# A change to a kernel

A Trainium2 kernel in Tile. Each change is traced through the code before it is run; then its result is given, and at the end why.

## The inputs

From the reference program:

~~~python
D_MODEL = 1024
BATCH = 1
SEQ = 512
DEPTH = 1
GRID_W = 64
CTX_LEN = 256
HEAD_DIM = 64
ATTN_HEADS = 8
ATTN_KV_HEADS = 2
GQA_GROUP = ATTN_HEADS // ATTN_KV_HEADS
RET_HEADS = 8
ATTN_WIDTH = ATTN_HEADS * HEAD_DIM
KV_WIDTH = ATTN_KV_HEADS * HEAD_DIM
RET_WIDTH = RET_HEADS * HEAD_DIM
MIX_WIDTH = ATTN_WIDTH + RET_WIDTH
IN_PROJ_WIDTH = ATTN_WIDTH + 2 * KV_WIDTH + 4 * RET_WIDTH
SPLITS = (ATTN_WIDTH, ATTN_WIDTH + KV_WIDTH, ATTN_WIDTH + 2 * KV_WIDTH,
          ATTN_WIDTH + 2 * KV_WIDTH + RET_WIDTH, ATTN_WIDTH + 2 * KV_WIDTH + 2 * RET_WIDTH,
          ATTN_WIDTH + 2 * KV_WIDTH + 3 * RET_WIDTH)
FFN_HIDDEN = -(-8 * D_MODEL // (3 * 256)) * 256
N_MOD = 6
QBLOCK = 128
RET_CHUNK = 128
ROPE_BASE = 10000.0
ATTN_SCALE = HEAD_DIM ** -0.5
EPS = 1e-6
N_MIXERS = 2
N_HY_LAYERS = (DEPTH + N_MIXERS - 1) // N_MIXERS
N_ML_LAYERS = DEPTH // N_MIXERS
SHORT_W = 3
HY_EMB_BANDS = 16
HY_EMB_DIM = 1 + 2 * HY_EMB_BANDS
HY_FILTER_WIDTH = 64
ML_HEADS = 4
def setup_inputs(seed=0):
    out = dict(first_inputs(seed))
    for name, value in second_inputs(seed + 1).items():
        if name != "x":
            out[name + "_2"] = value
    return out
def setup_inputs(seed=0):
    import zlib
    import numpy as np
    out = dict(_drawn_inputs(seed))
    spreads = {}
    factors = {'g_post_mix': 3.685,
     'g_pre_ffn': 2.929,
     'g_post_ffn': 3.753,
     'q_norm_g': 8.0,
     'k_norm_g': 8.0,
     'mod_b_2': 3.708,
     'norm_g_2': 8.0,
     'final_g_2': 19.845,
     'hy_b_in_2': 8.0,
     'hy_sc_b_2': 8.0,
     'hy_f_b1_2': 8.0,
     'hy_f_b2_2': 8.0,
     'hy_f_b3_2': 7.363,
     'hy_freq_2': 8.0,
     'hy_b_out_2': 200.0,
     'ffn_conv_b_2': 58.98}
    for name, (base, spread) in spreads.items():
        noise = np.random.default_rng([zlib.crc32(name.encode()), seed]).standard_normal(out[name].shape)
        drawn = base * np.exp(spread * noise) if base else spread * noise
        out[name] = jnp.asarray(drawn.astype(out[name].dtype))
    for name, factor in factors.items():
        out[name] = (out[name] * factor).astype(out[name].dtype)
    return out
~~~

## The kernel

This version passes the check below. Parts that the changes do not touch are left out, as marked.

~~~python
import math
from contextlib import ExitStack
import numpy as np
import concourse.bass as bass
from concourse import mybir
from concourse.masks import make_identity
F32 = mybir.dt.float32
F32R = mybir.dt.float32r
AF = mybir.ActivationFunctionType
ALU = mybir.AluOpType
AX = mybir.AxisListType
PSUM = bass.MemoryType.PSUM
DRAM = bass.MemoryType.DRAM
D = 1024
N = 512
NCTX = 256
KD = 8
# ... lines 18 to 25 stand in the diff
NT2 = 10
PARTS1 = ((0, 6), (6, 11))
PARTS2 = ((0, 6), (6, 11))
def build(ctx, tc, d):
    nc = tc.nc
    V, A, G, PE = nc.vector, nc.scalar, nc.gpsimd, nc.tensor
    uid = [0]
    def nm(s):
        uid[0] += 1
        return f"{s}_{uid[0]}"
    const = ctx.enter_context(tc.tile_pool(name="const", bufs=1))
    tmp = ctx.enter_context(tc.tile_pool(name="tmp", bufs=2))
    dram = ctx.enter_context(tc.tile_pool(name="dram", bufs=1, space=DRAM))
    psp = ctx.enter_context(tc.tile_pool(name="psp", bufs=2, space=PSUM))
    def t4(shape, dt=F32):
        return tmp.tile(shape, dt, tag="t4", name=nm("t4"), bufs=NT4)
    def t2(shape, dt=F32):
        return tmp.tile(shape, dt, tag="t2", name=nm("t2"), bufs=NT2)
    def sm(shape, dt=F32):
        return tmp.tile(shape, dt, tag="sm", name=nm("sm"), bufs=12)
# ... lines 46 to 62 stand in the diff
        ops = ([(a, c) for a, b, c, e in pairs] + [(a, e) for a, b, c, e in pairs]
               + [(b, c) for a, b, c, e in pairs])
        for i, (l, r) in enumerate(ops):
            PE.matmul(ps, l, r, start=start and i == 0, stop=stop and i == len(ops) - 1)
    def bcl(a, n):
        return a.rearrange("p (m o) -> p m o", o=1).to_broadcast([a.shape[0], a.shape[1], n])
    def hchunks(n):
        his, los = [], []
        for _ in range(n):
            a = t4([128, 2, 512], F32R)
            his.append(a[:, 0])
            los.append(a[:, 1])
        return his, los
    ident = const.tile([128, 128], F32, name="ident")
    make_identity(nc, ident)
    mhalf = const.tile([128, 8], F32, name="mhalf")
    G.memset(mhalf, -0.5)
# ... lines 80 to 108 stand in the diff
        return t
    vrows = t2([128, 4, 128])
    nc.sync.dma_start(out=vrows, in_=d["p_rows"].rearrange("(b p) e -> p b e", p=128))
    cols = const.tile([128, 512], F32, name="cols")
    pcol = pb()
    for b in range(4):
        PE.transpose(pcol[:, 128 * b:128 * b + 128], vrows[:, b], ident)
# ... lines 116 to 121 stand in the diff
    V.tensor_copy(selr, ident[:, 0:128:32].rearrange("p (a o) -> p a o", o=1).to_broadcast([128, 4, 128]))
    cm = const.tile([128, 2, 8, 32], F32, name="cm")
    V.memset(cm, 0.0)
    csl = const.tile([128, 24], F32, name="csl")
    A.activation(csl, cols[:, 0:24], AF.Silu)
    V.tensor_copy(cm[:, 0, :, 0], csl[:, 0:8])
    V.tensor_copy(cm[:, 0, :, 1], csl[:, 8:16])
    V.tensor_copy(cm[:, 1, :, 0], csl[:, 16:24])
    modc = const.tile([128, 2, 48], F32, name="modc")
    modcc = const.tile([128, 16], F32, name="modcc")
    mrow = {}
    def mod_round(blk, r):
# ... lines 134 to 144 stand in the diff
                PE.matmul(ps[32 * g:32 * g + 32], cm[:, blk, k], raws[g // 2][:, 512 * (g % 2):512 * (g % 2) + 512],
                          start=k == 0, stop=False, tile_position=(0, 32 * g))
            yield
        for g in range(4):
            PE.matmul(ps[32 * g:32 * g + 32], sel12[:, 4 * r + g], br, start=False, stop=True,
# ... lines 150 to 156 stand in the diff
        V.tensor_copy(modc[:, blk, 16 * r:16 * r + 16].rearrange("p (g q) -> p g q", g=4), src[:, :, :, 0])
        if blk == 0 and r == 0:
            V.tensor_copy(modcc.rearrange("p (g q) -> p g q", g=4), src[:, :, :, 1])
        mrow[blk, r] = ms
        yield
    def make_gate(blk, r, g0, gpost):
        dst = t4([128, 1024])
        for h in range(2):
            pg = pb()
            PE.matmul(pg, selr[:, g0 + h], mrow[blk, r], start=True, stop=True)
            o = slice(512 * h, 512 * h + 512)
            if gpost is None:
                A.activation(dst[:, o], pg, AF.Copy)
            else:
                V.tensor_tensor(dst[:, o], pg, gpost[:, o], op=ALU.mult)
        return dst
# ... lines 173 to 203 stand in the diff
    FCN = {2: 4, 3: 5}
    FS = [6, 7, 8, 9]
    FSN = {2: 10, 3: 11}
    def fwd_terms(part, name):
        base, neg = (FC, FCN) if part == 0 else (FS, FSN)
# ... lines 209 to 273 stand in the diff
    def fillers1():
        yield from mod_round(0, 1)
        yield from mod_round(0, 2)
        make_scale(2, modc[:, 0, 32:40], "g_pre_ffn")
    def fillers2():
        for r in range(3):
            yield from mod_round(1, r)
        make_scale(3, modc[:, 1, 8:16], "norm_g", 0)
        make_scale(4, modc[:, 1, 32:40], "norm_g", 8)
    filler = [fillers1(), fillers2()]
    def fill(i, n=1):
        for _ in range(n):
            next(filler[i], None)
# ... lines 287 to 301 stand in the diff
            for c0 in range(0, 8, 2):
                ps = pb()
                for c in range(c0, c0 + 2):
                    for u in range(2):
                        p0 = 256 * (c - c0) + 128 * u
                        PE.transpose(ps[:, p0:p0 + 128], self.xh[t - 1 + u][:, 128 * c:128 * c + 128], ident)
                hf = t2([128, 512])
                for c in range(c0, c0 + 2):
                    pc = ps[:, 256 * (c - c0):256 * (c - c0) + 256]
# ... lines 311 to 329 stand in the diff
    nc.sync.dma_start(out=pbc, in_=d["p_bcast"].partition_broadcast(128))
    qkg = pbc[:, 0:128].rearrange("p (a e) -> p a e", a=2)
    ropeg = t4([128, 2, 2, 4, 64])
    for s in range(2):
        for e in range(2):
            G.tensor_tensor(ropeg[:, s, e], rope[:, e],
                            qkg[:, s].rearrange("p (o e) -> p o e", o=1).to_broadcast([128, 4, 64]), op=ALU.mult)
    rpos = const.tile([128, 4], F32, name="rpos")
    nc.sync.dma_start(out=rpos, in_=d["k_rpos"])
    lg = const.tile([128, 2, 8], F32, name="lg")
    A.activation(lg, pbc[:, 128:144].rearrange("p (a e) -> p a e", a=2), AF.Exp)
    V.tensor_scalar(lg, lg, -1.0, None, op0=ALU.mult)
    qdec = const.tile([128, 8, 2], F32, name="qdec")
    kdec = const.tile([128, 8, 2], F32, name="kdec")
    for i in range(2):
        A.activation(qdec[:, :, i], lg[:, i], AF.Exp, scale=rpos[:, i:i + 1])
        A.activation(kdec[:, :, i], lg[:, i], AF.Exp, scale=rpos[:, 2 + i:3 + i])
    V.tensor_scalar(kdec, kdec, 0.125, None, op0=ALU.mult)
# ... lines 348 to 350 left out
        A.activation(cdec[s], lg[s, i], AF.Exp, scale=128.0)
# ... lines 352 to 361 left out
    def proj(c0, w, toks):
        out = {}
        big = [pa2(), pa2()]
        for t in toks:
            out[t] = pb() if t in ("c0", "c1") else big[t // 2][:, t % 2]
        ks = 1024 // w
        for k0 in range(0, 8, ks):
            wh, wl = wload(win[:, k0:k0 + ks, c0:c0 + w], [128, ks, w])
            for t in toks:
                xh, xl, u = (c_hi, c_lo, int(t[1])) if t in ("c0", "c1") else (h_hi, h_lo, t)
                s = slice(128 * u, 128 * u + 128)
                mm3(out[t][:, :w], [(xh[k0 + k][:, s], xl[k0 + k][:, s], wh[:, k], wl[:, k]) for k in range(ks)],
                    start=k0 == 0, stop=k0 + ks == 8)
        return out
    def rope_apply(out, src, cosb, sinb, nh):
        s3 = src.rearrange("p (h e) -> p h e", h=nh)
        bc = lambda a: a.rearrange("p (o e) -> p o e", o=1).to_broadcast([128, nh, 64])
        a = t2([128, nh, 64])
        b = t2([128, nh, 64])
        V.tensor_tensor(a, s3, bc(cosb), op=ALU.mult)
        V.tensor_tensor(b, s3, bc(sinb), op=ALU.mult)
        G.tensor_tensor(out[:, :, 0:32], a[:, :, 0:32], b[:, :, 32:64], op=ALU.subtract)
        G.tensor_tensor(out[:, :, 32:64], b[:, :, 0:32], a[:, :, 32:64], op=ALU.add)
    def T4(dst, src_of, eng=None):
        pt = pb()
        for c in range(4):
            PE.transpose(pt[:, 128 * c:128 * c + 128], src_of(c), ident)
        A.activation(dst, pt.rearrange("p (c e) -> p c e", c=4), AF.Copy)
    ALLT = ["c0", "c1", 0, 1, 2, 3]
    vr = [t4([128, 2, 512]) for _ in range(2)]
    vrc = t4([128, 2, 512])
    vch = lambda k: vrc[:, int(k[1])] if k in ("c0", "c1") else vr[k // 2][:, k % 2]
    pv = proj(1792, 512, ALLT)
    for t in ALLT:
        A.activation(vch(t), pv[t], AF.Copy)
    kT = [t4([128, 4, 256]) for _ in range(2)]
    st = [t4([128, 2, 512]) for _ in range(2)]
    stn = lambda n: st[n // 2][:, n % 2]
    pk = proj(1280, 512, ["c0", "c1", 0, 3, 1, 2])
    kfb = {}
    cur = [None]
    def state_step(s, cf, cb):
        ps = pb()
        for h in range(8):
            for i, c in ((0, cf), (1, cb)):
                PE.matmul(ps[64 * i:64 * i + 64, 64 * h:64 * h + 64], kfb[c][:, h, i], vch(c)[:, 64 * h:64 * h + 64],
                          start=True, stop=True, tile_position=(0, 64 * i))
# ... lines 409 to 439 left out
    pq = proj(768, 512, [0, 1, 2, 3])
    qn, qT, qfT = {}, {}, {}
    for t in range(4):
        qn_ = t2([128, 8, 64])
# ... lines 444 to 450 left out
        for hh in range(2):
# ... lines 452 to 460 left out
    def r_score(t):
        am = t4([128, 8, 128])
        for hh in range(2):
            pt = pb()
            for c in range(4):
                p0 = 64 * hh
                PE.matmul(pt[:, 128 * c:128 * c + 128], kT[t // 2][p0:p0 + 64, c, 128 * (t % 2):128 * (t % 2) + 128],
                          qT[t][p0:p0 + 64, c], start=True, stop=True)
            V.tensor_tensor(am[:, hh:8:2], pt.rearrange("p (c e) -> p c e", c=4), mask[:, hh:8:2], op=ALU.mult)
        ams[t] = am
    def r_out(t):
        po = pb()
        for h in range(8):
            s = slice(64 * h, 64 * h + 64)
            PE.matmul(po[:, s], ams[t][:, h], vr[t // 2][:, t % 2, s], start=True, stop=False)
            PE.matmul(po[:, s], qfT[t][:, h], stn(t)[:, s], start=False, stop=True)
        o3 = po.rearrange("p (h e) -> p h e", h=8)
        mu = sm([128, 3, 8])
        V.tensor_reduce(mu[:, 0], o3, axis=AX.X, op=ALU.add)
        V.tensor_scalar(mu[:, 0], mu[:, 0], 1.0 / 64, None, op0=ALU.mult)
        oc = t2([128, 8, 64])
        V.tensor_tensor(oc, o3, bcl(mu[:, 0], 64), op=ALU.subtract)
        sq = t2([128, 8, 64])
        A.activation(sq, oc, AF.Square, scale=0.125)
        V.tensor_reduce(mu[:, 1], sq, axis=AX.X, op=ALU.add)
        rstd(mu[:, 2], mu[:, 1])
        sg = sgate[t // 2][:, t % 2]
        G.tensor_tensor(oc, oc, bcl(mu[:, 2], 64), op=ALU.mult)
        V.tensor_tensor(sg, sg, oc.rearrange("p h e -> p (h e)"), op=ALU.mult)
    def r_trans(t):
        sg = sgate[t // 2][:, t % 2]
        pt = pb()
        for c in range(4):
            PE.transpose(pt[:, 128 * c:128 * c + 128], sg[:, 128 * c:128 * c + 128], ident)
        hl = rhl[t]
# ... lines 496 to 513 stand in the diff
        A.activation(sq, ps[:, 0:128], AF.Square, scale=0.125)
        V.tensor_reduce(ss[:, 0], sq.rearrange("p (h e) -> p h e", h=2), axis=AX.X, op=ALU.add)
        rstd(ss[:, 1], ss[:, 0])
        kn = t2([128, 2, 64])
        if t < 2:
            V.tensor_tensor(kn, ps[:, 0:128].rearrange("p (h e) -> p h e", h=2),
                            qkg[:, 1].rearrange("p (o e) -> p o e", o=1).to_broadcast([128, 2, 64]), op=ALU.mult)
# ... lines 521 to 523 left out
        V.tensor_tensor(kf, kn, bcl(ss[:, 1], 64), op=ALU.mult)
        kk = t2([128, 2, 2, 2, 64], F32R)
        A.activation(kk[:, :, 0], kf.rearrange("p h (o e) -> p h o e", o=1).to_broadcast([128, 2, 2, 64]), AF.Copy)
        for i in range(2):
            V.tensor_tensor(kk[:, :, 1, i], kf, f(kk[:, :, 0, 0]), op=ALU.subtract)
        pt = pb()
        for g in range(2):
            for l in range(2):
                o = 256 * g + 128 * l
                PE.transpose(pt[:, o:o + 128], f(kk[:, g, l]).rearrange("p i e -> p (i e)"), ident)
        for g in range(2):
            A.activation(akT[g][t // 3][:, :, 128 * (t % 3):128 * (t % 3) + 128],
                         pt[:, 256 * g:256 * g + 256].rearrange("p (l e) -> p l e", l=2), AF.Copy)
        vps = ps[:, 128:256].rearrange("p (h e) -> p h e", h=2)
# ... lines 538 to 547 stand in the diff
        V.tensor_reduce(ss[:, 0], sq.rearrange("p (h e) -> p h e", h=8), axis=AX.X, op=ALU.add)
        rstd(ss[:, 1], ss[:, 0])
        qn_ = t2([128, 8, 64])
        rope_apply(qn_, ps, ropeg[:, 0, 0, t], ropeg[:, 0, 1, t], 8)
        qf = t2([128, 8, 64])
        V.tensor_tensor(qf, qn_, bcl(ss[:, 1], 64), op=ALU.mult)
        qs = t4([128, 8, 128], F32R)
        A.activation(qs[:, :, 0:64], qf, AF.Copy)
        V.tensor_tensor(qs[:, :, 64:128], qf, f(qs[:, :, 0:64]), op=ALU.subtract)
        for hh in range(2):
            pt = pb()
            for c in range(4):
                PE.transpose(pt[:, 128 * c:128 * c + 128], f(qs[:, 4 * hh + c]), ident)
# ... lines 561 to 566 stand in the diff
        return t
    m_hi, m_lo = hchunks(4)
    att = {}
    steps = [(h, qh, u) for h in range(8) for qh in range(2) for u in range(2)]
    pns, pTs = {}, {}
    def a_score(h, qh, u):
        g, t = h // 4, 2 * qh + u
        s2 = pa2()
        for kh in range(2):
            for l in range(2):
                PE.matmul(s2[:, kh, 0:384], aqT[h // 2][:, h % 2, 128 * t:128 * t + 128], akT[g][kh][:, l],
                          start=l == 0, stop=l == 1)
        mx = sm([128, 4])
        V.tensor_reduce(mx[:, 0:1], s2[:, :, 0:384], axis=AX.XY, op=ALU.max)
        V.tensor_scalar(mx[:, 1:2], mx[:, 0:1], -0.125, None, op0=ALU.mult)
        pn = t4([128, 2, 384])
        A.activation(pn, s2[:, :, 0:384], AF.Exp, bias=mx[:, 1:2], scale=0.125, accum_out=mx[:, 2:3])
# ... lines 584 to 586 left out
    def a_trans(h, qh, u):
# ... lines 588 to 591 left out
        for kh in range(2):
            pt = pb()
# ... lines 594 to 599 left out
    def a_out(h, qh):
# ... lines 601 to 605 left out
        for i in range(2):
            for kc in range(6):
                PE.matmul(po, av[kc // 3][:, kc % 3, h // 4], pT[kc // 3][i][:, kc % 3], start=n == 0, stop=n == 11)
                n += 1
        lo = t2([64, 256])
        A.activation(lo, po[64:128], AF.Copy)
        V.tensor_tensor(att[h // 2][64 * (h % 2):64 * (h % 2) + 64, 256 * qh:256 * qh + 256], po[0:64], lo, op=ALU.add)
        if h % 2 == 1 and qh == 1:
            split(m_hi[h // 2], m_lo[h // 2], att.pop(h // 2))
    LAG = 2
    for i in range(len(steps) + LAG + 1):
# ... lines 617 to 619 left out
            a_trans(*steps[i - LAG])
        if i - LAG - 1 >= 0 and steps[i - LAG - 1][2] == 1:
            a_out(*steps[i - LAG - 1][:2])
        if i % 2 == 1:
            fill(0)
# ... lines 625 to 631 stand in the diff
        def mm(w, hf, k0, t, kk):
            mm3(po[t][hf], [(at(hi[k0 + k], t), at(lo[k0 + k], t), w[0][:, k], w[1][:, k]) for k in range(kk)],
                start=k0 == 0, stop=k0 + kk == nk)
        def ld(hf, k0):
            return wload(view[:, n0 + k0:n0 + k0 + 2, 512 * hf:512 * hf + 512], [128, 2, 512])
# ... lines 637 to 656 left out
    xt = [load_tok(d["x"][128 * t:128 * t + 128]) for t in range(4)]
    f_hi, f_lo = hchunks(8)
    nt = NormT(scol[:, 2], modc[:, 0, 24:32], f_hi, f_lo)
    def finish(t, po):
        ss = sm([128, 4])
        for h in range(2):
            junk = t2([128, 512])
            A.activation(junk, po[h], AF.Square, scale=1.0 / 32, accum_out=ss[:, h:h + 1])
        V.tensor_scalar(ss[:, 2:3], ss[:, 0:1], ss[:, 1:2], EPS, op0=ALU.add, op1=ALU.add)
        G.tensor_tensor(ss[:, 3:4], ss[:, 2:3], mhalf[:, 0:1], op=ALU.pow)
        for h in range(2):
            o = slice(512 * h, 512 * h + 512)
            g_ = t2([128, 512])
# ... lines 670 to 675 stand in the diff
            wh, wl = wload(view[:, k0:k0 + 4, c0:c0 + 256], [128, 4, 256])
            for i in range(2):
                s = slice(128 * i, 128 * i + 128)
                mm3(ps[i], [(wh[:, k, s], wl[:, k, s], hi[k0 + k], lo[k0 + k]) for k in range(4)],
                    start=k0 == 0, stop=k0 == 4)
        return ps
    def up_first(view, cs, hi, lo, pss):
        ws = [[wload(view[:, k0:k0 + 4, c0:c0 + 256], [128, 4, 256]) for k0 in (0, 4)] for c0 in cs]
        for th in range(2):
            o = slice(256 * th, 256 * th + 256)
            for w, ps in zip(ws, pss):
                for i in range(2):
                    s = slice(128 * i, 128 * i + 128)
                    mm3(ps[i][:, o], [(w[k // 4][0][:, k % 4, s], w[k // 4][1][:, k % 4, s], hi[k][:, o], lo[k][:, o])
# ... lines 690 to 693 left out
    def ffn(hi, lo, w_up, w_dn, act, y, part_done, finish, parts):
        upv = w_up.rearrange("(k p) n -> p k n", p=128)
        dnv = w_dn.rearrange("(k p) n -> p k n", p=128)
        for part, (p0, p1) in enumerate(parts):
            nch = 2 * (p1 - p0)
            hh, hl = [], []
            for jp in range(p0, p1):
# ... lines 701 to 703 left out
                cs = (FH + 256 * jp, 256 * jp)
# ... lines 705 to 719 left out
        V.tensor_tensor(s, s, bp, op=ALU.mult)
# ... lines 721 to 724 left out
    nt = NormT(scol[:, 3], modc[:, 1, 0:8], u_hi, u_lo)
    gate_f = [None]
    def part1(t, hf, ps):
        A.activation(y[t][:, 512 * hf:512 * hf + 512], ps, AF.Copy)
    def finish1(t, po):
        if t == 0:
            gate_f[0] = make_gate(0, 2, 2, rowvec("g_post_ffn"))
        ss = sm([128, 2])
        for h in range(2):
            o = slice(512 * h, 512 * h + 512)
            V.tensor_tensor(y[t][:, o], po[h], y[t][:, o], op=ALU.add)
        junk = t4([128, 1024])
        A.activation(junk, y[t], AF.Square, scale=1.0 / 32, accum_out=ss[:, 0:1])
        rstd(ss[:, 1:2], ss[:, 0:1])
        V.scalar_tensor_tensor(junk, y[t], ss[:, 1:2], gate_f[0], op0=ALU.mult, op1=ALU.mult)
# ... lines 740 to 747 stand in the diff
    V.tensor_tensor(cbias, cbias, col("sc_b", 0, 24), op=ALU.add)
    def hy_conv(ps, cidx, out):
        pr = t2([128, 512])
        A.activation(pr, ps, AF.Identity, bias=col("hy_b_in", cidx))
        A.activation(out, ps, AF.Identity, bias=cbias[:, cidx:cidx + 1], scale=col("sc_w", 24 + cidx))
        V.scalar_tensor_tensor(out[:, 1:512], pr[:, 0:511], col("sc_w", cidx), out[:, 1:512], op0=ALU.mult, op1=ALU.add)
        V.scalar_tensor_tensor(out[:, 0:511], pr[:, 1:512], col("sc_w", 48 + cidx), out[:, 0:511], op0=ALU.mult, op1=ALU.add)
    z = {}
    def hy_z(cp):
        cs = (1024 + 256 * cp, 2048 + 256 * cp)
        pss = pairs_ps()
        if cp == 0:
            up_first(hin, cs, u_hi, u_lo, pss)
        else:
            for c0, ps in zip(cs, pss):
                up_pair(hin, c0, u_hi, u_lo, ps)
# ... lines 764 to 772 left out
    def hy_x0(cp):
# ... lines 774 to 776 left out
        for i in range(2):
# ... lines 778 to 781 left out
            split(h[i], l[i], a_)
# ... lines 783 to 785 left out
    def hy_long(cb):
        zc = z[cb]
        zT = [t4([128, 4, 256], F32R) for _ in range(2)]
        for rr in range(2):
            pt = pb()
            for r2 in range(2):
                r = 2 * rr + r2
                for c2 in range(2):
                    PE.transpose(pt[:, 256 * r2 + 128 * c2:256 * r2 + 128 * c2 + 128], zc[:, c2, r:512:4], ident)
            p3 = pt.rearrange("p (r e) -> p r e", r=2)
# ... lines 796 to 802 stand in the diff
                    [(tb(ti)[0], tb(ti)[1], zT[0][:, r], zT[1][:, r]) for ti, r in fwd_terms(pt_, name)])
        Z = [t4([128, 2, 512]) for _ in range(2)]
        Zk = lambda k: Z[k // 2][:, k % 2]
        pp = pa2()
        trz(pp[:, 0], "P")
        trz(pp[:, 1], "Q")
        qs_ = t2([128, 512])
        A.activation(qs_, pp[:, 1], AF.Copy)
        V.tensor_tensor(Zk(0), pp[:, 0], qs_, op=ALU.add)
        V.tensor_tensor(Zk(2), pp[:, 0], qs_, op=ALU.subtract)
        pp = pa2()
        trz(pp[:, 0], "P'")
        trz(pp[:, 1], "Q'")
        qs_ = t2([128, 2, 256])
        A.activation(qs_[:, 0], pp[:, 1, 256:512], AF.Copy)
        A.activation(qs_[:, 1], pp[:, 1, 0:256], AF.Copy, scale=-1.0)
# ... lines 819 to 833 left out
        for (ka, kb_, op) in ((0, 2, ALU.add), (1, 3, ALU.add), (0, 2, ALU.subtract), (1, 3, ALU.subtract)):
            e_ = t2([128, 2, 256])
            G.tensor_tensor(e_, Yk(ka), Yk(kb_), op=op)
            hl = t4([128, 2, 2, 256], F32R)
# ... lines 838 to 851 left out
        for c2 in range(2):
            c = 2 * cb + c2
            pt = pb()
# ... lines 855 to 873 left out
    G.tensor_tensor(bo, bo, gate1, op=ALU.mult)
    xt = []
    for t in range(4):
        xt.append(load_tok(xsave[128 * t:128 * t + 128]))
        G.tensor_tensor(xt[t], xt[t], bo, op=ALU.add)
    f_hi, f_lo = hchunks(8)
    nt = NormT(scol[:, 4], modc[:, 1, 24:32], f_hi, f_lo)
    def finish_h(t, po):
        for h in range(2):
            o = slice(512 * h, 512 * h + 512)
            g_ = t2([128, 512])
# ... lines 885 to 890 stand in the diff
        return col("conv_w", i) if i < 99 else col("conv_w2", i - 99)
    def act2(j, ap, gp, oh, ol):
        acc = t2([128, 512])
        A.activation(acc, gp, AF.Identity, bias=col("conv_b", j), scale=cw(4, j))
        a3 = acc.rearrange("p (r c) -> p r c", r=8)
        g3 = gp.rearrange("p (r c) -> p r c", r=8)
        for dr in (-1, 0, 1):
            for dc in (-1, 0, 1):
# ... lines 899 to 901 left out
                c0, c1 = max(0, -dc), min(64, 64 - dc)
                oo = a3[:, r0:r1, c0:c1]
                V.scalar_tensor_tensor(oo, g3[:, r0 + dr:r1 + dr, c0 + dc:c1 + dc], cw(3 * (dr + 1) + dc + 1, j), oo,
                                       op0=ALU.mult, op1=ALU.add)
        A.activation(acc, acc, AF.Silu)
        V.tensor_tensor(acc, acc, ap, op=ALU.mult)
# ... lines 908 to 915 left out
    def finish2(t, po):
# ... lines 917 to 921 left out
        ss = sm([128, 2])
        junk = t4([128, 1024])
        A.activation(junk, xt[t], AF.Square, scale=1.0 / 32, accum_out=ss[:, 0:1])
# ... lines 925 to 928 left out
def _constants():
# ... lines 930 to 940 left out
    delta = np.abs(np.linspace(math.log(1e-2) / 1.5, math.log(1e-2) / 0.3, D)).astype(f4)
# ... lines 942 to 1013 left out
~~~

## The check

Each version is built for the chip and then run in the instruction-level simulator with its race detector on. The run must end, and the outputs must be finite and agree with the reference within bounds. A version can fail by a data race, a semaphore race, a deadlock, NaN or inf, wrong values, a read of memory that it has not written, or a refusal by the build. The simulator fills memory that was never written with NaN and refuses most reads of bytes that still belong to an earlier tile. Tile gives a tile its slot at its first write; tiles of one tag take their slots in the order in which the code first writes them, while other ready work may be reordered; a deadlock over slots is found when the kernel is built. The race detector takes semaphore waits and drains, with what follows from them, as order. Queue order serves between TensorE's matmuls and transposes, except in the row-tile case below; on another engine it does not order a compute instruction's write after an earlier compute instruction's read, whatever the distance. It also counts as data races, when nothing orders them, two engines on one PSUM bank and 32-partition quadrant, reads included; two matmuls from different row tiles of one tiling mode into one bank and quadrant; and two Pool instructions in which different Q7 cores both read or both write the same 16 partitions, the cores being counted from each operand's start partition. A wait on an engine's compute instruction covers its earlier compute instructions. Most reads of SBUF or PSUM bytes last written under another tensor's name are refused, padding included.

## Change 1, to the kernel above

~~~diff
--- before.py
+++ after.py
@@ -18,8 +18,7 @@
 FH = 2816
 EPS = 1e-6
 C1 = 6.28125
-C2 = 0.0019350051879882812
-C3 = 2.0 * math.pi - C1 - C2
+C2 = 2.0 * math.pi - C1
 MAGIC = 12582912.0
 PI_LO = 3.1415925
 NT4 = 29
@@ -46,17 +45,22 @@
     def pa2():
         return psp.tile([128, 2, 512], F32, tag="pa", name=nm("pa"), bufs=2)
     def pb():
-        return psp.tile([128, 512], F32, tag="pb", name=nm("pb"), bufs=4)
+        return psp.tile([128, 512], F32, tag="pb", name=nm("pb"), bufs=3)
+    def pg():
+        return psp.tile([128, 512], F32, tag="pg", name=nm("pg"), bufs=1)
     def f(ap):
         return ap.bitcast(F32)
     def split(hi, lo, src):
         A.activation(hi, src, AF.Copy)
         V.tensor_tensor(lo, src, f(hi), op=ALU.subtract)
-    def wload(view, shape):
+    def wload(view, shape, own=True):
         raw = tmp.tile(shape, F32, tag="raw", name=nm("raw"), bufs=4)
         nc.sync.dma_start(out=raw, in_=view)
-        hi = tmp.tile(shape, F32R, tag="hi", name=nm("hi"), bufs=4)
-        lo = tmp.tile(shape, F32R, tag="lo", name=nm("lo"), bufs=4)
+        if own:
+            hi = tmp.tile(shape, F32R, tag="hi", name=nm("hi"), bufs=4)
+            lo = tmp.tile(shape, F32R, tag="lo", name=nm("lo"), bufs=4)
+        else:
+            hi, lo = t4(shape, F32R), t4(shape, F32R)
         split(hi, lo, raw)
         return hi, lo
     def mm3(ps, pairs, start=True, stop=True):
@@ -80,29 +84,20 @@
     def rstd(out, ms):
         G.tensor_scalar(out, ms, 1.0, EPS, op0=ALU.mult, op1=ALU.add)
         G.tensor_tensor(out, out, mhalf[:, :out.shape[-1]], op=ALU.pow)
-    fpar = t4([64, 708])
-    nc.sync.dma_start(out=fpar, in_=d["p_filter"])
-    negt = const.tile([128, 4], F32, name="negt")
-    nc.scalar.dma_start(out=negt, in_=d["k_negt"])
-    delta = t4([128, 1024])
-    nc.scalar.dma_start(out=delta, in_=d["k_delta"].partition_broadcast(128))
-    wor = []
-    for w in range(2):
-        t = t4([128, 1024])
-        for h in range(2):
-            nc.sync.dma_start(out=t[64 * h:64 * h + 64], in_=d["hy_f_wout_2"][:, 1024 * w:1024 * w + 1024])
-        wor.append(t)
     tabs = {}
-    def load_tabs(i0, i1, eng):
+    def load_tabs(i0, i1):
+        raws = {}
         for i in range(i0, i1):
-            raw = t2([128, 4, 128])
-            eng.dma_start(out=raw, in_=d["k_tab"][:, 4 * i:4 * i + 4])
+            raws[i] = t2([128, 4, 128])
+            nc.sync.dma_start(out=raws[i], in_=d["k_tab"][:, 4 * i:4 * i + 4])
+        return raws
+    def split_tabs(raws):
+        for i, raw in raws.items():
             hl = t4([128, 2, 4, 128], F32R)
             split(hl[:, 0], hl[:, 1], raw)
             tabs[i] = hl
     def tb(i):
         return tabs[i // 4][:, 0, i % 4], tabs[i // 4][:, 1, i % 4]
-    load_tabs(0, 3, nc.scalar)
     def load_tok(src, eng=None):
         t = t4([128, 1024])
         (eng or nc.sync).dma_start(out=t, in_=src)
@@ -116,6 +111,9 @@
     V.tensor_copy(cols, pcol)
     def col(key, i=0, w=1):
         return cols[:, _ROWS[key] + i:_ROWS[key] + i + w]
+    fpar = t4([128, 708])
+    for h in range(2):
+        nc.sync.dma_start(out=fpar[64 * h:64 * h + 64], in_=d["p_filter"])
     sel12 = const.tile([12, 12, 32], F32, name="sel12")
     V.tensor_copy(sel12, ident[:12, :12].rearrange("p (a o) -> p a o", o=1).to_broadcast([12, 12, 32]))
     selr = const.tile([128, 4, 128], F32, name="selr")
@@ -134,11 +132,12 @@
         w = d["w_mod"] if blk == 0 else d["mod_w_2"]
         br = t2([12, 512])
         nc.sync.dma_start(out=br, in_=d["b_mod"] if blk == 0 else d["mod_b_2"])
-        ps = pb()
+        ps = pg()
         for k in range(8):
             raws = []
             for h in range(2):
-                raw = tmp.tile([128, 1024], F32, tag="raw", name=nm("raw"), bufs=4)
+                tag = ("raw", "hi", "lo")[k % 3] if blk + r == 0 else "raw"
+                raw = tmp.tile([128, 1024], F32, tag=tag, name=nm("raw"), bufs=4)
                 nc.sync.dma_start(out=raw, in_=w[128 * k:128 * k + 128, 2048 * r + 1024 * h:2048 * r + 1024 * h + 1024])
                 raws.append(raw)
             for g in range(4):
@@ -150,7 +149,7 @@
                       tile_position=(0, 32 * g))
         ms = tmp.tile([128, 512], F32, tag="ms", name=nm("ms"), bufs=4)
         V.tensor_copy(ms, ps)
-        pt = pb()
+        pt = pg()
         for q in range(4):
             PE.transpose(pt[:, 128 * q:128 * q + 128], ms[:, 128 * q:128 * q + 128], ident)
         src = pt.rearrange("p (q g e) -> p g q e", q=4, g=4)
@@ -173,31 +172,61 @@
     scol = const.tile([128, 5, 8], F32, name="scol")
     def make_scale(i, sc, gk, g0=0):
         V.scalar_tensor_tensor(scol[:, i], sc, 1.0, col(gk, g0, 8), op0=ALU.add, op1=ALU.mult)
+    wor = []
+    def load_wor(ch2):
+        t = t4([128, 2, 512])
+        for h in range(2):
+            src = d["hy_f_wout_2"].rearrange("k (w n) -> k w n", w=2)[:, :, 512 * ch2:512 * ch2 + 512]
+            nc.sync.dma_start(out=t[64 * h:64 * h + 64], in_=src)
+        wor.append(t)
+    first = mod_round(0, 0)
+    next(first)
+    load_wor(0)
+    negt = const.tile([128, 4], F32, name="negt")
+    nc.sync.dma_start(out=negt, in_=d["k_negt"])
+    delta = t4([128, 1024])
+    nc.sync.dma_start(out=delta, in_=d["k_delta"].partition_broadcast(128))
+    next(first)
+    raws = load_tabs(0, 3)
+    for _ in range(6):
+        next(first)
+    tok_in = {}
+    for name, n in (("ctx", 2), ("x", 4)):
+        for t in range(n):
+            tok_in[name, t] = load_tok(d[name][128 * t:128 * t + 128])
+    load_wor(1)
     fbt = fpar[:, 192:196]
-    hcur = fpar[0:33, 196:708]
-    hw = (fpar[0:33, 0:64], fpar[:, 64:128], fpar[:, 128:192])
+    hcur = None
     for l in range(3):
-        ps = pb()
-        PE.matmul(ps[:64], hw[l], hcur, start=True, stop=True)
-        u = t2([64, 512])
-        V.tensor_scalar(u, ps[:64], fbt[:, l:l + 1], fbt[:, 3:4], op0=ALU.add, op1=ALU.mult)
-        kq = t2([64, 512])
+        ps = pb()[:, 0:256]
+        for h in range(2):
+            p = slice(64 * h, 64 * h + 64)
+            if l == 0:
+                q = slice(64 * h, 64 * h + 33)
+                PE.matmul(ps[p], fpar[q, 0:64], fpar[q, 196 + 256 * h:452 + 256 * h], start=True, stop=True,
+                          tile_position=(64 * h, 64 * h))
+            else:
+                PE.matmul(ps[p], fpar[p, 64 * l:64 * l + 64], hcur[p], start=True, stop=True,
+                          tile_position=(64 * h, 64 * h))
+        u = t2([128, 256])
+        V.tensor_scalar(u, ps, fbt[:, l:l + 1], fbt[:, 3:4], op0=ALU.add, op1=ALU.mult)
+        kq = t2([128, 256])
         V.tensor_scalar(kq, u, 1.0 / (2.0 * math.pi), MAGIC, op0=ALU.mult, op1=ALU.add)
         V.tensor_scalar(kq, kq, MAGIC, None, op0=ALU.subtract)
-        for cst in (C1, C2, C3):
+        for cst in (C1, C2):
             V.scalar_tensor_tensor(u, kq, -cst, u, op0=ALU.mult, op1=ALU.add)
         V.tensor_scalar(u, u, PI_LO, -PI_LO, op0=ALU.min, op1=ALU.max)
-        hcur = t2([64, 512])
+        hcur = t2([128, 256])
         A.activation(hcur, u, AF.Sin)
     hst = t2([128, 512], F32R)
-    A.activation(hst[0:64], hcur, AF.Copy)
-    V.tensor_tensor(hst[64:128], hcur, f(hst[0:64]), op=ALU.subtract)
-    wo = []
-    for w in range(2):
-        hl = [t4([128, 1024], F32R) for _ in range(2)]
-        split(hl[0], hl[1], wor[w])
-        wo.append(hl)
-    kspec = dram.tile([128, 2, 4, 2, 512], F32, name="kspec")
+    hrd = t2([128, 256], F32R)
+    A.activation(hrd, hcur, AF.Copy)
+    for h in range(2):
+        p = slice(64 * h, 64 * h + 64)
+        o = slice(256 * h, 256 * h + 256)
+        A.activation(hst[0:64, o], hrd[p].bitcast(F32), AF.Copy)
+        V.tensor_tensor(hst[64:128, o], hcur[p], f(hrd[p]), op=ALU.subtract)
+    kspec = dram.tile([128, 4, 4, 2, 256], F32, name="kspec")
     ones = const.tile([128, 32], F32, name="ones")
     V.memset(ones, 1.0)
     FC = [0, 1, 2, 3]
@@ -209,65 +238,67 @@
         r0 = 0 if name[0] == "P" else 1
         r1 = r0 + 2
         return [(base[r0], r0), (neg[r1] if name[1:] else base[r1], r1)]
-    sabs = t4([128, 1024])
-    for ch2 in range(2):
-        cs = slice(512 * ch2, 512 * ch2 + 512)
-        ab = [[], []]
+    sinv = const.tile([128, 8], F32, name="sinv")
+    f_ab = {}
+    def filter_taps(q):
+        wo = t4([128, 2, 2, 256], F32R)
+        split(wo[:, 0], wo[:, 1], wor[q // 2][:, :, 256 * (q % 2):256 * (q % 2) + 256])
+        ab = []
+        psum = pg()
         for r in range(4):
-            win_ = t2([128, 512])
-            A.activation(win_, delta[:, cs], AF.Exp, scale=negt[:, r:r + 1])
-            hh = []
+            win_ = t2([128, 256])
+            A.activation(win_, delta[:, 256 * q:256 * q + 256], AF.Exp, scale=negt[:, r:r + 1])
+            ps = pb()
+            for l in range(2):
+                PE.matmul(ps, hst[:, 128 * r:128 * r + 128], wo[:, l].rearrange("p w e -> p (w e)"),
+                          start=l == 0, stop=l == 1)
+            hv = t2([128, 2, 256])
+            V.tensor_tensor(hv, ps.rearrange("p (w e) -> p w e", w=2),
+                            win_.rearrange("p (o e) -> p o e", o=1).to_broadcast([128, 2, 256]), op=ALU.mult)
+            if r == 0:
+                V.memset(hv[0:1, 1], 0.0)
+            sa = t2([128, 2, 256])
+            for i, op in enumerate((ALU.add, ALU.subtract)):
+                G.tensor_tensor(sa[:, i], hv[:, 0], hv[:, 1], op=op)
+            hl = t4([128, 2, 2, 256], F32R)
+            split(hl[:, 0], hl[:, 1], sa)
+            ab.append(hl)
+            av_ = t2([128, 512])
+            A.activation(av_, hv.rearrange("p w e -> p (w e)"), AF.Abs)
+            PE.matmul(psum[32 * r:32 * r + 32], ones, av_, start=True, stop=True, tile_position=(0, 32 * r))
+        sr = t2([128, 512])
+        V.tensor_copy(sr, psum)
+        pt = pg()
+        for i in range(4):
+            PE.transpose(pt[:, 128 * i:128 * i + 128], sr[:, 128 * i:128 * i + 128], ident)
+        s4 = sm([128, 4])
+        V.tensor_reduce(s4, pt.rearrange("p (i g e) -> p i g e", i=4, g=4)[:, :, :, 0], axis=AX.X, op=ALU.add)
+        so = sinv[:, 2 * q:2 * q + 2]
+        V.tensor_tensor(so, s4[:, 0:2], s4[:, 2:4], op=ALU.add)
+        V.reciprocal(so, so)
+        f_ab[q] = ab
+    def filter_dft(q):
+        ab = f_ab.pop(q)
+        kb = [t4([128, 2, 2, 256]) for _ in range(2)]
+        def tr(ps, part, tpart, name):
+            mm3(ps, [(tb(ti)[0], tb(ti)[1], ab[r][:, 0, part], ab[r][:, 1, part]) for ti, r in fwd_terms(tpart, name)])
+        for i, (pn_, qn_) in enumerate((("P", "Q"), ("P'", "Q'"))):
             ps = pa2()
-            for w in range(2):
-                for l in range(2):
-                    PE.matmul(ps[:, w], hst[:, 128 * r:128 * r + 128], wo[w][l][:, cs], start=l == 0, stop=l == 1)
-                hv = t2([128, 512])
-                V.tensor_tensor(hv, ps[:, w], win_, op=ALU.mult)
-                if w == 1 and r == 0:
-                    V.memset(hv[0:1], 0.0)
-                hh.append(hv)
-            for i, op in enumerate((ALU.add, ALU.subtract)):
-                sa = t2([128, 512])
-                G.tensor_tensor(sa, hh[0], hh[1], op=op)
-                hl = t4([128, 2, 512], F32R)
-                split(hl[:, 0], hl[:, 1], sa)
-                ab[i].append(hl)
-            for w in range(2):
-                av_ = t2([128, 512])
-                A.activation(av_, hh[w], AF.Abs)
-                if r == 0 and w == 0:
-                    V.tensor_copy(sabs[:, cs], av_)
-                else:
-                    G.tensor_tensor(sabs[:, cs], sabs[:, cs], av_, op=ALU.add)
-        for part in range(2):
-            src = ab[part]
-            kb = [t4([128, 2, 512]) for _ in range(2)]
-            def tr(ps, pt_, name):
-                mm3(ps, [(tb(ti)[0], tb(ti)[1], src[r][:, 0], src[r][:, 1]) for ti, r in fwd_terms(pt_, name)])
-            ps = pa2()
-            tr(ps[:, 0], part, "P")
-            tr(ps[:, 1], part, "Q")
+            for part in range(2):
+                o = slice(256 * part, 256 * part + 256)
+                tr(ps[:, 0, o], part, part, pn_)
+                tr(ps[:, 1, o], part, part if i == 0 else 1 - part, qn_)
             qs_ = t2([128, 512])
-            A.activation(qs_, ps[:, 1], AF.Copy)
-            V.tensor_tensor(kb[0][:, 0], ps[:, 0], qs_, op=ALU.add)
-            V.tensor_tensor(kb[1][:, 0], ps[:, 0], qs_, op=ALU.subtract)
-            ps = pa2()
-            tr(ps[:, 0], part, "P'")
-            tr(ps[:, 1], 1 - part, "Q'")
-            qs_ = t2([128, 512])
-            A.activation(qs_, ps[:, 1], AF.Copy)
-            s1 = ALU.add if part == 0 else ALU.subtract
-            s3 = ALU.subtract if part == 0 else ALU.add
-            V.tensor_tensor(kb[0][:, 1], ps[:, 0], qs_, op=s1)
-            V.tensor_tensor(kb[1][:, 1], ps[:, 0], qs_, op=s3)
-            for i in range(2):
-                nc.sync.dma_start(out=kspec[:, ch2, 2 * i:2 * i + 2, part], in_=kb[i])
-    sinv = const.tile([128, 8], F32, name="sinv")
-    ps = pb()
-    for c in range(8):
-        PE.matmul(ps[:, 32 * c:32 * c + 32], sabs[:, 128 * c:128 * c + 128], ones, start=True, stop=True)
-    V.reciprocal(sinv, ps[:, 0:256:32])
-    for _ in mod_round(0, 0):
+            if i == 0:
+                A.activation(qs_, ps[:, 1], AF.Copy)
+            else:
+                A.activation(qs_[:, 0:256], ps[:, 1, 0:256], AF.Copy)
+                A.activation(qs_[:, 256:512], ps[:, 1, 256:512], AF.Copy, scale=-1.0)
+            for n, op in enumerate((ALU.add, ALU.subtract)):
+                V.tensor_tensor(kb[n][:, i].rearrange("p a e -> p (a e)"), ps[:, 0], qs_, op=op)
+        for n in range(2):
+            nc.sync.dma_start(out=kspec[:, q, 2 * n:2 * n + 2], in_=kb[n])
+    for _ in first:
         pass
     make_scale(0, modc[:, 0, 8:16], "g_pre_mix")
     make_scale(1, modcc[:, 8:16], "g_pre_mix")
@@ -287,15 +318,14 @@
     class NormT:
         def __init__(self, scale, bias, hi, lo):
             self.scale, self.bias, self.hi, self.lo, self.xh = scale, bias, hi, lo, {}
-        def tile(self, t, src):
-            xn = t4([128, 1024])
+        def tile(self, t, src, keep=True):
             ss = sm([128, 2])
-            A.activation(xn, src, AF.Square, scale=1.0 / 32, accum_out=ss[:, 0:1])
+            xn = t4([128, 1024]) if keep else src
+            junk = tmp.tile([128, 1024], F32, tag="junk", name=nm("junk"), bufs=1)
+            A.activation(junk, src, AF.Square, scale=1.0 / 32, accum_out=ss[:, 0:1])
             rstd(ss[:, 1:2], ss[:, 0:1])
             V.tensor_scalar(xn, src, ss[:, 1:2], None, op0=ALU.mult)
             self.xh[t] = xn
-            if t % 2 == 1:
-                self.pair(t)
         def pair(self, t):
             scale, bias = self.scale, self.bias
             o = slice(128 * (t - 1), 128 * (t - 1) + 256)
@@ -311,19 +341,27 @@
                     hc = hf[:, 256 * (c - c0):256 * (c - c0) + 256]
                     A.activation(self.hi[c][:, o], pc, AF.Identity, bias=bias[:, c:c + 1], scale=scale[:, c:c + 1])
                     V.tensor_scalar(hc, pc, scale[:, c:c + 1], bias[:, c:c + 1], op0=ALU.mult, op1=ALU.add)
-                    V.tensor_tensor(self.lo[c][:, o], hc, f(self.hi[c][:, o]), op=ALU.subtract)
+                    eng = G if c0 % 4 == 2 else V
+                    eng.tensor_tensor(self.lo[c][:, o], hc, f(self.hi[c][:, o]), op=ALU.subtract)
     c_hi, c_lo = [], []
     for _ in range(4):
         t = t4([128, 2, 2, 256], F32R)
         c_hi += [t[:, 0, i] for i in range(2)]
         c_lo += [t[:, 1, i] for i in range(2)]
-    nt = NormT(scol[:, 1], modcc[:, 0:8], c_hi, c_lo)
+    split_tabs(raws)
+    for q in range(4):
+        filter_taps(q)
+        filter_dft(q)
+    ntc = NormT(scol[:, 1], modcc[:, 0:8], c_hi, c_lo)
     for t in range(2):
-        nt.tile(t, load_tok(d["ctx"][128 * t:128 * t + 128], nc.scalar))
+        ntc.tile(t, tok_in["ctx", t], keep=False)
     h_hi, h_lo = hchunks(8)
     nt = NormT(scol[:, 0], modc[:, 0, 0:8], h_hi, h_lo)
     for t in range(4):
-        nt.tile(t, load_tok(d["x"][128 * t:128 * t + 128], nc.scalar))
+        nt.tile(t, tok_in["x", t], keep=False)
+    ntc.pair(1)
+    nt.pair(1)
+    nt.pair(3)
     rope = t2([128, 2, 4, 64])
     nc.sync.dma_start(out=rope, in_=d["k_rope"])
     pbc = const.tile([128, 144], F32, name="pbc")
@@ -496,18 +534,10 @@
         p3 = pt.rearrange("p (c e) -> p c e", c=4)
         A.activation(hl[:, 0], p3, AF.Copy)
         V.tensor_tensor(hl[:, 1], p3, f(hl[:, 0]), op=ALU.subtract)
-    for step in range(6):
-        if step < 4:
-            r_score(step)
-        if 1 <= step < 5:
-            r_out(step - 1)
-        if step >= 2:
-            r_trans(step - 2)
-        fill(0)
     akT = [[t4([128, 2, 384], F32R) for _ in range(2)] for _ in range(2)]
     av = [t4([128, 3, 2, 128], F32R) for _ in range(2)]
     pkv = proj(512, 256, ALLT)
-    for t in range(6):
+    def akv(t):
         ps = pkv[ALLT[t]]
         ss = sm([128, 2, 2])
         sq = t2([128, 128])
@@ -538,10 +568,23 @@
         va = av[t // 3][:, t % 3]
         A.activation(va[:, :, 0:64], vps, AF.Copy)
         V.tensor_tensor(va[:, :, 64:128], vps, f(va[:, :, 0:64]), op=ALU.subtract)
+    r_score(0)
+    r_out(0)
+    r_score(1)
+    for t in range(6):
+        akv(t)
+        if t == 1:
+            r_out(1)
+            r_score(2)
+        if t == 3:
+            r_trans(0)
+            r_out(2)
+            r_score(3)
+        fill(0)
     aqT = [t4([128, 2, 512], F32R) for _ in range(4)]
-    pq = proj(0, 512, [0, 1, 2, 3])
-    for t in range(4):
-        ps = pq[t]
+    paq = proj(0, 512, [0, 1, 2, 3])
+    def aq(t):
+        ps = paq[t]
         ss = sm([128, 2, 8])
         sq = t2([128, 512])
         A.activation(sq, ps, AF.Square, scale=0.125)
@@ -561,6 +604,14 @@
             for c2 in range(2):
                 A.activation(aqT[2 * hh + c2][:, :, 128 * t:128 * t + 128],
                              pt[:, 256 * c2:256 * c2 + 256].rearrange("p (c e) -> p c e", c=2), AF.Copy)
+    aq(0)
+    r_trans(1)
+    r_out(3)
+    aq(1)
+    r_trans(2)
+    aq(2)
+    r_trans(3)
+    aq(3)
     def rowvec(key):
         t = t4([128, 1024])
         nc.sync.dma_start(out=t, in_=d[key].partition_broadcast(128))
@@ -625,7 +676,7 @@
     fill(0, 99)
     def out_proj(view, hi, lo, nk, n0, finish, stagger):
         big = [pa2(), pa2()]
-        sml = [pb() for _ in range(4)]
+        sml = [pb() for _ in range(3)] + [pg()]
         po = [[big[t // 2][:, t % 2], sml[t]] for t in range(4)]
         def at(a, t):
             return a(t) if callable(a) else a[:, 128 * t:128 * t + 128]
@@ -670,6 +721,8 @@
             V.scalar_tensor_tensor(g_, po[h], ss[:, 3:4], gate[:, o], op0=ALU.mult, op1=ALU.mult)
             V.tensor_tensor(xt[t][:, o], xt[t][:, o], g_, op=ALU.add)
         nt.tile(t, xt[t])
+        if t % 2 == 1:
+            nt.pair(t)
     out_proj(d["w_out"].rearrange("(k p) n -> p k n", p=128), m_hi + r_hi, m_lo + r_lo, 8, 0, finish, True)
     def up_pair(view, c0, hi, lo, ps):
         for k0 in range(0, 8, 4):
@@ -740,8 +793,10 @@
         V.tensor_tensor(xt[t], xt[t], junk, op=ALU.add)
         nc.sync.dma_start(out=xsave[128 * t:128 * t + 128], in_=xt[t])
         nt.tile(t, xt[t])
+        if t % 2 == 1:
+            nt.pair(t)
     ffn(f_hi, f_lo, d["w_ffn_in"], d["w_ffn_out"], act1, y, part1, finish1, PARTS1)
-    load_tabs(0, 6, nc.sync)
+    split_tabs(load_tabs(0, 6))
     hin = d["hy_w_in_2"].rearrange("(k p) n -> p k n", p=128)
     cbias = const.tile([128, 24], F32, name="cbias")
     V.tensor_tensor(cbias, col("sc_w", 24, 24), col("hy_b_in", 0, 24), op=ALU.mult)
@@ -796,7 +851,7 @@
             split(zT[0][:, 2 * rr:2 * rr + 2], zT[1][:, 2 * rr:2 * rr + 2], p3)
         kq = [t4([128, 2, 2, 256]) for _ in range(2)]
         for i in range(2):
-            nc.sync.dma_start(out=kq[i], in_=kspec[:, cb // 2, 2 * i:2 * i + 2, :, 256 * (cb % 2):256 * (cb % 2) + 256])
+            nc.sync.dma_start(out=kq[i], in_=kspec[:, cb, 2 * i:2 * i + 2])
         def trz(ps, name):
             for pt_ in range(2):
                 mm3(ps[:, 256 * pt_:256 * pt_ + 256],
@@ -885,6 +940,8 @@
             V.tensor_tensor(g_, po[h], gate1[:, o], op=ALU.mult)
             V.tensor_tensor(xt[t][:, o], xt[t][:, o], g_, op=ALU.add)
         nt.tile(t, xt[t])
+        if t % 2 == 1:
+            nt.pair(t)
     out_proj(d["hy_w_out_2"].rearrange("(k p) n -> p k n", p=128), o_hi, o_lo, 8, 0, finish_h, True)
     def cw(tap, j):
         i = 22 * tap + j
~~~

### Trace

1. The diff in order.
 - Constants: C2 and C3 merge.
 - PSUM: `pb` goes from 4 to 3 buffers, and a new `pg` has 1. `wload` gains `own`.
 - Early loads are removed, and `load_tabs` is cut into a load and a split.
 - `fpar` becomes [128, 708], filled by two DMAs.
 - `mod_round` uses `pg` for `ps` and `pt`; its raw tiles spread over tags raw, hi, lo when `blk + r == 0`.
 - `load_wor`, `first` and `tok_in` are new. The filter MLP runs in two 64-row halves, and `hrd` feeds `hst`.
 - `kspec` is now [128,4,4,2,256]; `filter_taps` and `filter_dft` are rewritten.
 - `NormT.tile` has `keep`, a `junk` tag and no implicit `pair`; some `lo` work moves to G.
 - Retention steps interleave with `akv` and `aq`. `out_proj` takes 3 `pb` plus `pg`. The three `finish` functions call `pair`. The `kspec` read is reindexed.

2. PSUM total. `pa` takes 2×2 banks, `pb` 3, `pg` 1: 8 banks, exactly full. In `make_gate`, `pg = pb()` binds a local name, so the outer `pg` is untouched.

3. SBUF space; the new tag is `junk`, 4096 bytes. t4 is 29×4096 = 118784, t2 20480, raw/hi/lo 49152, ms 8192, junk 4096, sm 12×96 = 1152: 201856. Printed const tiles: ident 512, mhalf 32, cols 2048, sel12 1536, selr 2048, cm 2048, csl 96, modc 384, modcc 64, scol 160, negt 32, ones 128, sinv 32, pbc 576, rpos 32, lg/qdec/kdec 192, cbias 96, together 10016. The sum is 211872 against about 212992 (the Trainium skill's SBUF page gives 224 KiB less 16 KiB scratch). About 1100 bytes remain. `cdec` and any other const lie in lines left out; the printed tiles fit.

4. Does `pg` with one slot lock up in `mod_round`? `ps=pg()` takes matmuls over k=0..7, then `V.tensor_copy(ms, ps)` is its last read; only then is `pt` first written. `first` advances 1+1+6 = 8 yields and is drained by `for _ in first` before any `filter_taps`. In `filter_taps`, `psum` is copied to `sr` before `pt` is written. These orders are acyclic.

5. Tags in round 0: k=0 uses raw, 1 hi, 2 lo, 3 raw, with two tiles each against 4 slots. Each is consumed by the same k's matmuls, so k=6's two raws reuse slots of finished ones. No wait points forwards.

6. The MLP. For h=0, l=0: stationary `fpar[0:33,0:64]`, moving columns 196:452, output partitions 0–63. For h=1: rows 64–96, columns 452:708, output 64–127, position (64,64). Two row tiles share a bank; do they share a quadrant? Outputs are quadrants 0–1 and 2–3, so no. The Trainium skill's PSUM page makes the hazard one of bank and quadrant. `fbt` spans 128 rows, and both halves are written by the two DMAs.

7. Range reduction: C1 = 201/32 has 8 significant bits, so `kq*C1` stays exact for kq to about 2^16. C2, about 1.935e-3, rounds in fp32 with error near 1e-10; times kq in the hundreds that is about 1e-8. Values stay in bounds.

8. `hst`: `hrd` is written fully by ACT. For h=1, `hst[0:64,256:512]` takes `hrd[64:128]`, a shift between 32-aligned starts. The subtract's inputs `hcur[p]` and `hrd[p]` start in the same quadrant, so the Vector hang rule does not apply. Both column halves and both row halves are covered before `hst[:,128r:...]` is read.

9. `filter_taps`. `wor[q//2]` is [128,2,512] with 64 rows duplicated; `wo[:,l]` flattens to (w,e), 512 columns, one bank. `hv[0:1,1]` zeroes w=1 at r=0, as the old code did. The `ones` matmuls go to quadrant r with row tile 0, so four starts clear four separate zero regions. After transposing, block i = 0,1 is w=0 and 2,3 is w=1; reducing over g sums r; adding `s4[:,0:2]` and `s4[:,2:4]` gives channels 256q to 256q+255 for `sinv[:,2q:2q+2]`. Every column is written by q=3.

10. `filter_dft`. Two groups share a bank at columns 0:256 and 256:512. Does the second `start` damage the first? It clears bits, not data, and the first group has ended in TensorE order. Signs: for i=1, part 1, `qs_` is negated, so n=0 subtracts and n=1 adds, matching old `s1` and `s3`. `kb[n][:,i]` goes to k = 2n+i; the reader `kspec[:, cb, 2i:2i+2]` has the same [128,2,2,256] order. Tables reach index 11; `split_tabs(raws)` supplies three groups of four beforehand.

11. t2 early: 3 raws, `br`, hst, hrd and the MLP's u, kq, old and new hcur reach about 10 of 10 in the tightest count, and hst is first written after u and kq are done. Reload `load_tabs(0,6)` holds 6. t4 early: fpar, two wor, delta, 6 tokens, 3 tabs, then wo 1, ab 4, kb 2: 20 of 29.

12. `NormT.tile`: `keep=False` scales in place after the Square has read `src`; `junk` absorbs that output. Every caller now calls `pair`: c 1, x 1 and 3, and odd t in the three finishes. G's new subtract has SBUF operands only, all from partition 0, so the cores stay on their own partitions.

13. Interleave. pkv holds c0 and c1 in two `pb`; `r_score` and `r_out` cycle the third. `akv(0)` and `akv(1)` free the others. Both `pa` tiles are read by `akv(5)` before `paq` writes. t4: h 8, ropeg, mask, vr 2, st 2, kT 2, qfT 4, sgate 2 is about 22 (c tiles end with pkv); adding ams, then akT and av, peaks near 28 before `r_out` frees more. qT and kfb allocations are in lines left out. The filler occupies only `pg`, which nothing here needs.

14. `out_proj` with `pg` for t=3. After attention and `fill(0, 99)`, fillers1 has ended, so `pg` is free. In `finish`, `pair(1)` comes once t=0 and 1 are read, leaving two `pb`. In `ffn`, could fillers2 hold `pg` open over a down projection? A round spans 9 yields; the calls `fill(1)` are in lines left out, as is when `finish1`'s `make_gate` asks for its `pb`. Neither cycle is shown by a printed line.

15. Forecast: the riskiest access is the single `pg` bank shared by mod rounds, taps and `out_proj`; the copies `V.tensor_copy(ms, ps)` and `V.tensor_copy(sr, psum)` and the drain `fill(0, 99)` close it where lines are printed. The remaining doubts are slot deadlock and the narrow SBUF margin. A pass is expected.

Verdict before the run: it passes the check (chance of passing: 73 in 100).

### Result

The version passed the check.

## Why change 1 passed

A near version deadlocked:

~~~text
DeadlockException: Deadlock detected!
Tile pb_842_3902 (needed by I-3957, InstMatmult from kernel.py::70) is waiting for a slot of tag 'pb' of pool 'psp' (bufs=3); all of that tag's slots are held by pb_839_3899, pb_840_3900, pb_841_3901.
Tile hi_862_4037 (needed by I-4039, InstActivation from kernel.py::54) is waiting for a slot of tag 'hi' of pool 'tmp' (bufs=4); all of that tag's slots are held by hi_847_3935, hi_853_3995, hi_856_4025, hi_859_4031.
Tile raw_938_4349 (needed by I-4350, InstDMACopy from kernel.py::58) is waiting for a slot of tag 'raw' of pool 'tmp' (bufs=4); all of that tag's slots are held by raw_861_4035, raw_864_4041, raw_932_4337, raw_935_4343.
[cut]
~~~

From that version to this one (the hunks that bear on the fault; 11 others are left out):

~~~diff
--- before.py
+++ after.py
@@ -660,5 +677,5 @@
     def out_proj(view, hi, lo, nk, n0, finish, stagger):
         big = [pa2(), pa2()]
-        sml = [pb() for _ in range(4)]
+        sml = [pb() for _ in range(3)] + [pg()]
         po = [[big[t // 2][:, t % 2], sml[t]] for t in range(4)]
         def at(a, t):
~~~

The weak place is `out_proj`, which holds four [128, 512] accumulators beside two `pa` tiles while `pb` now has `bufs=3`. The line that keeps it right is `sml = [pb() for _ in range(3)] + [pg()]`: three tiles fit three slots, and the fourth takes the single `pg` bank.

The near version had `sml = [pb() for _ in range(4)]`. Its message shows `pb_842_3902` waiting on bufs=3 while `pb_839_3899`, `pb_840_3900` and `pb_841_3901` hold every slot. Four consecutive names fit that list comprehension, and the waiting instruction is an InstMatmult, as `mm3` would issue. The three holders are likely released only after later accumulation steps, which need weights such as `hi_862_4037` that wait for a slot too. The waits on `hi` and `raw` are likely the same block, since weights not yet consumed keep their slots. The exact loop order in `out_proj` is left out.

For the first `out_proj`, `pg` is free because `fillers1` has ended by then. In later calls, `fillers2` must give it up without a cycle; the `fill(1)` calls are not printed, and the pass shows that the build found no cycle there. The deciding rule, that a tile waits for a slot of its tag, comes from the message and the check's terms.

The trace in hindsight. The forecast was right. Step 14 decided it, through `pg` "for t=3" and `fill(0, 99)`, with step 2's full eight banks behind it. It never set four live accumulators against three `pb` slots, the count on which the near version broke.

One sentence of step 13 is false as written: the filler does not occupy only `pg`, since `mod_round` also takes a `t2` slot for `br`, `raw` tiles and an `ms` slot; of PSUM it takes only `pg`. Step 3's sum recounts: 201856 plus 10016 is 211872, about 1,000 below about 212,800.

Step 3 leaves `cdec` unseen. Step 13's "near 28" is a guess. Step 14 leaves `fillers2` and `make_gate`'s `pb` open. The pass settles these space and slot doubts for this build; nothing about a chip follows.

To carry over. When a change lowers the buffer count of a PSUM tag, count for every caller the tiles of that tag that must be live together, up to their last read, and check that any borrowed tag comes free at that point without a cycle.
